# A change to a kernel

A Trainium2 kernel in Tile for eight cores. Each change is traced through the code before it is run; then its result is given, and at the end why.

## The inputs

From the reference program:

~~~python
D_MODEL = 1024
BATCH = 1
SEQ = 512
DEPTH = 1
PLE_DIM = 256
EPS = 1e-6
N_HEADS_MLA = 8
QK_NOPE_DIM = 64
QK_ROPE_DIM = 32
QK_HEAD_DIM = QK_NOPE_DIM + QK_ROPE_DIM
V_HEAD_DIM = 64
Q_LORA_RANK = 768
KV_LORA_RANK = 256
MLA_WIDTH = N_HEADS_MLA * V_HEAD_DIM
ROPE_BASE = 10000.0
Q_BLOCK = 128
HYENA_WIDTH = 512
FILTER_EMB_DIM = 33
FILTER_ORDER = 64
DECAY_TARGET = 1e-2
FAST_DECAY_PCT = 0.3
SLOW_DECAY_PCT = 1.5
MIX_WIDTH = MLA_WIDTH + HYENA_WIDTH
IN_PROJ_WIDTH = Q_LORA_RANK + KV_LORA_RANK + QK_ROPE_DIM + 3 * HYENA_WIDTH
D_FF = 2816
kernel_name = "hybrid_mla_hyena_convffn_ple_block"
_first_inputs = setup_float32
_narrow_inputs = setup_float32
~~~

## The kernel

This version passes the check below. Parts that the changes do not touch are left out, as marked.

~~~python
import math
from contextlib import ExitStack
import numpy as np
import ml_dtypes
import concourse.bass as bass
from concourse import mybir
BF = mybir.dt.bfloat16
F32 = mybir.dt.float32
HF = mybir.dt.float16
AF = mybir.ActivationFunctionType
OP = mybir.AluOpType
AX = mybir.AxisListType
MT = [(0, 128), (128, 128), (256, 96)]
GROUPS = [list(range(8))]
EPS = 1e-6
CORES = ("core_a", "core_b", "hbm")
def input_shard_spec():
    return {
        "p": (None, None, CORES, None),
        "w_uq": (None, None, CORES),
        "w_ukv": (None, None, CORES),
        "w_down": (None, CORES, None),
        "hyena_bias": (None, CORES),
    }
# ... lines 25 to 40 left out
    fb = np.linspace(1e-4, 15, 16, dtype=f32)
# ... lines 42 to 55 left out
def kernel(tc, ins, outs):
    nc = tc.nc
    V, S, G, T, Q = nc.vector, nc.scalar, nc.gpsimd, nc.tensor, nc.sync
    ds = bass.ds
    cf_np, dft_np, dfk_np, z_np, dec_np = _consts()
    cf_d = nc.inline_tensor(cf_np, name="cf_const")
    dft_d = nc.inline_tensor(dft_np, name="dft_const")
    dfk_d = nc.inline_tensor(dfk_np, name="dfk_const")
    z_d = nc.inline_tensor(z_np, name="z_const")
    dec_d = nc.inline_tensor(dec_np, name="dec_const")
    id_d = nc.inline_tensor(np.eye(128).astype(ml_dtypes.bfloat16), name="id_const")
    pid = Q.partition_id()
    with ExitStack() as es:
        sb = es.enter_context(tc.sbuf_pool(name="sb", bufs=1))
        pp = es.enter_context(tc.psum_pool(name="pp", bufs=1))
        ET = mybir.EngineType
        es.enter_context(tc.manual_schedule(engines={ET.PE, ET.Activation, ET.SP, ET.DVE, ET.Pool}))
        nps = [0]
        def ps(shape, dt=F32, tag="mm", bufs=6):
            nps[0] += 1
            return pp.tile(shape, dt, name=f"ps{nps[0]}", tag=tag, bufs=bufs)
        def pss(shape, dt=F32):
            return ps(shape, dt, tag="px", bufs=1)
        def st(shape, dt, name, tag=None, bufs=1):
            return sb.tile(shape, dt, name=name, tag=tag or name, bufs=bufs)
        def after(a, b, sync=True):
            tc.add_manual_dep(a.ins, b.ins.name, mybir.DependencyInfo(
                mybir.DependencyClass.Sync if sync else mybir.DependencyClass.NoSync, mybir.DependencyReason.DATA), reason="order")
# ... lines 84 to 86 left out
        warm_ps = ps([128, 512], tag="warm", bufs=1)
        def warm(n, cols=512):
            for _ in range(n):
                T.matmul(warm_ps[:, 0:cols], wm[:, 0:128], wm[:, 0:cols], start=True, stop=True)
        fst = st([128, 3, 64], BF, "fst")
        fwbd = st([128, 3, 128], F32, "fwbd")
        G.memset(fst[:, 0], 0.0)
        G.memset(fwbd[:], 0.0)
        ident = st([128, 128], BF, "ident")
        S.dma_start(out=ident[:], in_=id_d[:])
        for h in range(2):
            S.dma_start(out=fst[64 * h:64 * h + 33, 0], in_=ins["filt_w1"][0])
        fbr = st([4, 128], BF, "fbr")
        for j, nm in enumerate(["filt_b1", "filt_b2", "filt_b3", "filt_freq"]):
            G.dma_start(out=fbr[j:j + 1].rearrange("a (h b) -> a h b", h=2), in_=ins[nm][:, :].unsqueeze(1).broadcast_to([1, 2, 64]))
        for j in range(1, 3):
            for h in range(2):
# ... lines 104 to 108 left out
        ind = st([128, 2], BF, "ind")
# ... lines 110 to 112 left out
        ones_b = st([128, 128], BF, "ones_b")
# ... lines 114 to 117 left out
        ones_f = st([128, 128], F32, "ones_f")
# ... lines 119 to 123 left out
        W = ins["w_in"][0].rearrange("(t p) d -> p t d", p=128)
        xd = ins["x"][0].rearrange("(t p) d -> p t d", p=128)
        rmix = st([8, 128], BF, "rmix")
        Q.dma_start(out=rmix[:], in_=ins["norm_mix"][0].rearrange("(a b) -> a b", b=128))
        x_sb = st([128, 4, 1024], BF, "x_sb", tag="A8")
        w0 = st([128, 8, 128], BF, "w0")
        Q.dma_start(out=w0[:, :, 0:96], in_=W[:, :, ds(pid * 96, 96)])
        Q.dma_start(out=w0[:, :, 96:128], in_=W[:, :, ds(pid * 32 + 768, 32)])
        zT = st([128, 256], F32, "zT")
        for i in range(4):
            Q.dma_start(out=x_sb[:, i], in_=xd[:, i])
        gcb = st([128, 1], BF, "gcb")
        Q.dma_start(out=gcb[0:96], in_=ins["q_norm"][0][ds(pid * 96, 96)].rearrange("(a b) -> a b", b=1))
        Q.dma_start(out=gcb[96:128], in_=ins["kv_norm"][0][ds(pid * 32, 32)].rearrange("(a b) -> a b", b=1))
        wh = st([128, 8, 192], BF, "wh")
        for j in range(3):
            Q.dma_start(out=wh[:, :, 64 * j:64 * j + 64], in_=W[:, :, ds(pid * 64 + (1056 + 512 * j), 64)])
        Q.dma_start(out=zT[:], in_=z_d[:])
        wkp = st([128, 8, 32], BF, "wkp")
        Q.dma_start(out=wkp[:], in_=W[:, :, 1024:1056])
        grow = st([1, 192], BF, "grow")
        Q.dma_start(out=grow[:, 0:96], in_=ins["qk_norm_q"][:, :])
        Q.dma_start(out=grow[:, 96:192], in_=ins["qk_norm_k"][:, :])
        crow = st([4, 192], BF, "crow")
        Q.dma_start(out=crow[0:3].rearrange("a (j b) -> a j b", j=3),
                    in_=ins["short_conv_w"][0].rearrange("a (j b) -> a j b", j=3)[:, :, ds(pid * 64, 64)])
        Q.dma_start(out=crow[3:4].rearrange("a (j b) -> a j b", j=3),
                    in_=ins["short_conv_b"].rearrange("a (j b) -> a j b", j=3)[:, :, ds(pid * 64, 64)])
        frow = st([4, 2, 352], BF, "frow")
        Q.dma_start(out=frow[0:3], in_=ins["ffn_conv_w"][0].rearrange("a (j b) -> a j b", j=2)[:, :, ds(pid * 352, 352)])
        Q.dma_start(out=frow[3:4], in_=ins["ffn_conv_b"].rearrange("a (j b) -> a j b", j=2)[:, :, ds(pid * 352, 352)])
        cf = st([128, 256], F32, "cf")
        Q.dma_start(out=cf[:], in_=cf_d[:])
        wuq = st([96, 8, 96], BF, "wuq")
        Q.dma_start(out=wuq[:], in_=ins["w_uq"][0].rearrange("(r p) n -> p r n", p=96))
        wukv = st([128, 8, 128], BF, "wukv")
        Q.dma_start(out=wukv[96:128], in_=ins["w_ukv"][0].rearrange("(r p) n -> p r n", p=32))
# ... lines 161 to 174 left out
        U_ = ins["w_up"][0].rearrange("(t p) d -> p t d", p=128)
        def load(out, in_, dep=None):
            d = Q.dma_start(out=out, in_=in_)
            if dep is not None:
                after(d, dep)
        def loads_mid(dep):
            fo = ins["filt_w_out"][0].rearrange("p (j c) -> p j c", j=2)[:, :, ds(pid * 64, 64)]
            for h in range(2):
                load(fwo[64 * h:64 * h + 64, h].rearrange("p (j c) -> p j c", j=2), fo, dep)
            load(hb[:], ins["hyena_bias"][:, :])
            load(dec[:].rearrange("p a b c -> p (a b) c"), dec_d[:].rearrange("p a b c -> p (a b) c")[:, :, ds(pid * 64, 64)])
            for i in range(4):
                load(dfk[:, i], dfk_d[:, i])
            for i in range(4):
                load(dft[:, i], dft_d[:, i])
            load(rows[0:8, 0:64], ins["out_norm_hyena"][0].rearrange("(a b) -> a b", b=64))
            load(rows[0:8, 64:128], ins["out_norm_attn"][0].rearrange("(a b) -> a b", b=64))
            load(rows[8:16, :], ins["norm_ffn"][0].rearrange("(a b) -> a b", b=128))
            load(xblk[:], ins["x"][0][ds(pid * 64, 64), :])
            wo_a = ins["w_out"][0][0:512].rearrange("(r p) n -> p r n", p=64)
            wo_h = ins["w_out"][0][512:1024].rearrange("(r p) n -> p r n", p=64)
            for j in range(4):
                load(wout[64:128, 2 * j:2 * j + 2], wo_a[:, 2 * j:2 * j + 2])
                load(wout[0:64, 2 * j:2 * j + 2], wo_h[:, 2 * j:2 * j + 2])
            for j in range(2):
                load(wup[:, 0, 4 * j:4 * j + 4], U_[:, 4 * j:4 * j + 4, ds(pid * 352, 352)])
        def loads_late1(dep):
            for j in range(2):
                load(wup[:, 1, 4 * j:4 * j + 4], U_[:, 4 * j:4 * j + 4, ds(pid * 352 + 2816, 352)], dep)
            load(pblk[:], ins["p"][0, 0])
            load(prow[:], ins["ple_norm"][:, :])
            load(wple[:], ins["w_ple"][0].rearrange("(t p) n -> p t n", p=128))
        def loads_late2(dep):
            load(wdn[:, 0:2], ins["w_down"][0][0:256].rearrange("(t p) n -> p t n", p=128), dep)
            load(wdn[0:96, 2], ins["w_down"][0][256:352])
        nr = [0]
        def rsqrt(out, x, shape):
            nr[0] += 1
            k = nr[0]
            I32 = mybir.dt.int32
            ti = st(shape, I32, f"rsi{k}")
            yi = st(shape, I32, f"rsy{k}")
            tf = st(shape, F32, f"rst{k}")
            y = yi[:].bitcast(F32)
            ops = [lambda: V.tensor_scalar(ti[:], x.bitcast(I32), 1, None, op0=OP.logical_shift_right),
                   lambda: V.tensor_scalar(yi[:], ti[:], -1.0, float(0x5F3759DF), op0=OP.mult, op1=OP.add)]
            for it in range(2):
                o = out if it == 1 else y
                ops += [lambda: V.scalar_tensor_tensor(tf[:], y, -0.5, y, op0=OP.mult, op1=OP.mult),
                        lambda: V.tensor_tensor(tf[:], tf[:], x, op=OP.mult),
                        lambda o=o: V.scalar_tensor_tensor(o, tf[:], 1.5, y, op0=OP.add, op1=OP.mult)]
            return ops
        def weave(*lists):
            for k in range(max(len(l) for l in lists)):
                for l in lists:
                    if k < len(l):
                        l[k]()
        def conv3(out, dg, src):
            T.matmul(out(0, 512), dg(1), src(0, 512), start=True, stop=False)
            T.matmul(out(1, 512), dg(0), src(0, 511), start=False, stop=False)
            T.matmul(out(0, 511), dg(2), src(1, 512), start=False, stop=True)
        MAGIC = 12582912.0
        INV2PI = 1.0 / (2.0 * math.pi)
        hcur = [zT]
        fsc = st([128, 4], F32, "fsc")
        h3 = st([128, 256], BF, "h3")
        ftt = [st([128, 256], F32, f"ftt{j}", tag="ftt", bufs=2) for j in range(3)]
        ftm = [st([128, 256], F32, f"ftm{j}", tag="ftm", bufs=1) for j in range(3)]
        fh = [st([128, 256], F32, f"fh{j}") for j in range(2)]
        def filt_a(j):
            pf = ps([128, 256])
            T.matmul(pf[:], fwbd[:, j], hcur[0][:], start=True, stop=True)
            S.activation(ftt[j][:], pf[:], AF.Identity, scale=fsc[:, 3:4], bias=fsc[:, j:j + 1])
        def filt_b(j):
            V.tensor_scalar(ftm[j][:], ftt[j][:], MAGIC, MAGIC, op0=OP.add, op1=OP.subtract)
            V.tensor_tensor(ftt[j][:], ftt[j][:], ftm[j][:], op=OP.subtract)
        def filt_c(j):
            o = fh[j] if j < 2 else h3
            S.activation(o[:], ftt[j][:], AF.Sin, scale=2.0 * math.pi * (1 - 2e-7))
            hcur[0] = o
        ssx = st([128, 4], F32, "ssx")
        junk = st([128, 1024], BF, "junk", tag="f2k", bufs=8)
        def sq_x(i):
            S.activation(junk[:], x_sb[:, i], AF.Square, accum_out=ssx[:, i:i + 1])
        gmix = st([128, 8], F32, "gmix")
        gcf = st([128, 1], F32, "gcf")
        w0h = st([128, 8, 128], HF, "w0h")
        xT = st([128, 8, 512], BF, "xT")
        c_sb = st([128, 2, 256], HF, "c_sb")
        csq = st([128, 2, 256], BF, "csq")
        stt = st([128, 4, 2], F32, "stt")
        ident_f = st([128, 128], F32, "ident_f")
        warm(8)
        pr = pss([128, 8], BF)
        T.transpose(pr[:], rmix[:], ident[0:8, 0:8])
        V.tensor_copy(gmix[:], pr[:])
        V.tensor_copy(ident_f[:], ident[:])
        identh = st([128, 128], HF, "identh")
        V.tensor_copy(identh[:], ident[:])
        warm(2)
        pts, pcs = {}, {}
        def x_tr(i):
            pts[i] = ps([128, 8, 128], BF)
            for c in range(8):
                T.transpose(pts[i][:, c], x_sb[:, i, 128 * c:128 * c + 128], ident[:])
            V.tensor_copy(xT[:, 0:4, 128 * i:128 * i + 128], pts[i][:, 0:4])
            S.activation(xT[:, 4:8, 128 * i:128 * i + 128], pts[i][:, 4:8], AF.Copy)
        def x_mm(i):
            h = i // 2
            if i % 2 == 0:
                pcs[h] = ps([128, 2, 128])
            for c in range(8):
                T.matmul(pcs[h][:, i % 2], w0h[:, c], xT[:, c, 128 * i:128 * i + 128], start=(c == 0), stop=(c == 7))
            if i % 2:
                V.tensor_scalar(c_sb[:, h], pcs[h][:].rearrange("p a b -> p (a b)"), gcf[:], None, op0=OP.mult)
                S.activation(csq[:, h], pcs[h][:].rearrange("p a b -> p (a b)"), AF.Square)
        for hf in range(2):
            G.tensor_tensor(w0h[:, 4 * hf:4 * hf + 4], w0[:, 4 * hf:4 * hf + 4],
                            gmix[:, 4 * hf:4 * hf + 4].unsqueeze(2).broadcast_to([128, 4, 128]), op=OP.mult)
        sq_x(0)
        x_tr(0)
        x_tr(1)
        x_tr(2)
        x_mm(0)
        V.tensor_copy(gcf[:], gcb[:])
        x_mm(1)
        x_tr(3)
        x_mm(2)
        x_mm(3)
        warm(1)
        pst = pss([128, 4, 2])
        for i in range(4):
            T.matmul(pst[:, i], csq[:, i // 2, 128 * (i % 2):128 * (i % 2) + 128], ind[:], start=True, stop=True)
        V.tensor_copy(stt[:], pst[:])
        c_all = [st([128, 8, 256], HF, f"c_all{h}") for h in range(2)]
        st_all = st([128, 8, 8], F32, "st_all")
        whh = st([128, 8, 192], HF, "whh")
        wkph = st([128, 8, 32], HF, "wkph")
        sx = st([128, 4], F32, "sx")
        rx = st([128, 4], F32, "rx")
        dgx = st([128, 4, 128], F32, "dgx")
        sxe = st([128, 4], F32, "sxe")
        gqk = st([128, 192], F32, "gqk")
        cpar = st([128, 2, 4], F32, "cpar")
        rC = st([128, 2, 4, 32], F32, "rC")
        rS = st([128, 2, 4, 32], F32, "rS")
        gkk = st([128, 64], F32, "gkk")
        dgh = st([128, 2, 3, 128], BF, "dgh")
        rbc = st([128, 512], F32, "rbc", tag="f2k", bufs=8)
        with tc.collective(replica_groups=GROUPS, shared_outs=[c_all[0][:], c_all[1][:], st_all[:]], sems=3) as cc:
# ... lines 325 to 329 left out
            for h in range(2):
                G.tensor_copy(fwbd[64 * h:64 * h + 64, :, 64 * h:64 * h + 64], fst[64 * h:64 * h + 64])
            pfb = pss([128, 4], BF)
            T.transpose(pfb[:], fbr[:], ident[0:4, 0:4])
            fb = st([128, 4], F32, "fb")
            V.tensor_copy(fb[:], pfb[:])
            for i in range(1, 4):
                sq_x(i)
            for c in range(8):
                V.tensor_scalar(whh[:, c, 0:128], wh[:, c, 0:128], gmix[:, c:c + 1], None, op0=OP.mult)
                if c == 0:
                    V.tensor_scalar(fsc[:, 3:4], fb[:, 3:4], INV2PI, None, op0=OP.mult)
                if c == 3:
                    V.tensor_scalar(fsc[:, 0:3], fb[:, 0:3], fsc[:, 3:4], None, op0=OP.mult)
            V.tensor_tensor(wkph[:], wkp[:], gmix[:].unsqueeze(2).broadcast_to([128, 8, 32]), op=OP.mult)
            G.tensor_tensor(whh[:, :, 128:192], wh[:, :, 128:192], gmix[:].unsqueeze(2).broadcast_to([128, 8, 64]), op=OP.mult)
            filt_a(0)
            ph1 = ps([128, 512])
            for c in range(8):
                T.matmul(ph1[:], whh[:, c, 0:128], xT[:, c], start=(c == 0), stop=(c == 7))
            pg = pss([128, 192])
            T.matmul(pg[:], ones_b[0:1, :], grow[:], start=True, stop=True)
            S.activation(gqk[:], pg[:], AF.Copy)
            pr3 = pss([128, 2, 4], BF)
            T.transpose(pr3[:, 0], crow[:, 0:128], ident[0:4, 0:4])
            T.transpose(pr3[:, 1], crow[:, 64:192], ident[0:4, 0:4])
            V.tensor_copy(cpar[:], pr3[:])
            ph2 = ps([128, 512])
            for c in range(8):
                T.matmul(ph2[64:128], whh[:, c, 128:192], xT[:, c], start=(c == 0), stop=(c == 7))
            pkp = pss([128, 4, 32])
            for i in range(4):
                for c in range(8):
                    T.matmul(pkp[:, i], xT[:, c, 128 * i:128 * i + 128], wkph[:, c], start=(c == 0), stop=(c == 7))
            filt_b(0)
            filt_c(0)
            V.tensor_scalar(sx[:], ssx[:], 1.0 / 1024, EPS, op0=OP.mult, op1=OP.add)
            kp = st([128, 4, 32], F32, "kp")
            S.activation(kp[:], pkp[:], AF.Copy)
            skq = st([128, 4, 32], F32, "skq")
            S.activation(skq[:], pkp[:], AF.Square)
            weave(rsqrt(rx[:], sx[:], [128, 4]), [lambda: V.tensor_scalar(sxe[:], sx[:], EPS, None, op0=OP.mult)])
            for i in range(4):
                V.tensor_scalar(dgx[:, i], ident_f[:], rx[:, i:i + 1], None, op0=OP.mult)
            rope = cf[:].rearrange("p (i f) -> p i f", i=4)
            for a in (1, 0):
                gpe = gqk[:, 96 * a + 64:96 * a + 96]
                bq = lambda g, n: g.unsqueeze(1).broadcast_to([128, 4, n])
                G.tensor_tensor(rC[:, a], rope[:, :, 0:32], bq(gpe, 32), op=OP.mult)
                G.tensor_tensor(rS[:, a, :, 0:16], rope[:, :, 32:48], bq(gpe[:, 16:32], 16), op=OP.mult)
                G.tensor_tensor(rS[:, a, :, 16:32], rope[:, :, 48:64], bq(gpe[:, 0:16], 16), op=OP.mult)
            G.tensor_tensor(gkk[:], gqk[:, 0:64], gqk[:, 96:160], op=OP.mult)
            cc.wait_inc(s0, i0, acquire=[c_all[0][:]])
            cc.wait_inc(s1, i1, acquire=[c_all[1][:]])
            cc.wait_inc(s2, i2, acquire=[st_all[:]])
        def rope_of(E, dst, src, a, nm):
            kra = st([128, 4, 32], F32, f"ra{nm}")
            krb = st([128, 4, 32], F32, f"rb{nm}")
            E.tensor_tensor(kra[:], src, rC[:, a], op=OP.mult)
            E.tensor_tensor(krb[:, :, 0:16], src[:, :, 16:32], rS[:, a, :, 0:16], op=OP.mult)
            E.tensor_tensor(krb[:, :, 16:32], src[:, :, 0:16], rS[:, a, :, 16:32], op=OP.mult)
            E.tensor_tensor(dst, kra[:], krb[:], op=OP.add)
        fpar = st([128, 6, 4], F32, "fpar")
        dgf = st([128, 6, 3, 128], BF, "dgf")
        def dgf_make(m):
            cn = MT[m][1]
            for j in (m, m + 3):
                for k in range(3):
                    G.tensor_scalar(dgf[0:cn, j, k], ident[0:cn], fpar[0:cn, j, k:k + 1], None, op0=OP.mult)
        pkv = ps([128, 4, 128])
        pq = ps([128, 4, 96])
        for i in range(4):
            o = 128 * (i % 2)
            for r in range(8):
                T.matmul(pkv[:, i], c_all[i // 2][96:128, r, o:o + 128], wukv[96:128, r], start=(r == 0), stop=(r == 7))
        filt_a(1)
        for i in range(4):
# ... lines 407 to 409 left out
        pbc = pss([128, 512])
        for i in range(4):
            T.matmul(pbc[:, 128 * i:128 * i + 128], ones_f[:], dgx[:, i], start=True, stop=True)
        warm(3)
        sqk = st([128, 4, 64], F32, "sqk")
        sqq = st([128, 4, 96], F32, "sqq")
        S.activation(sqk[:], pkv[:, :, 0:64], AF.Square)
        S.activation(rbc[:], pbc[:], AF.Copy)
# ... lines 418 to 420 left out
        skp = st([128, 4], F32, "skp")
        rx2 = st([128, 4], F32, "rx2")
        ms = st([128, 4, 2], F32, "ms")
        mkv = st([128, 4], F32, "mkv")
        al = st([128, 4], F32, "al")
        mq = st([128, 4], F32, "mq")
        tm0 = st([128, 4], F32, "tm0")
        rxm = st([128, 4], F32, "rxm")
        s3 = st([128, 2, 4], F32, "s3")
        nk = st([128, 4], F32, "nk")
        akn = st([128, 4], F32, "akn")
        akp = st([128, 4], F32, "akp")
        nq = st([128, 4], F32, "nq")
        rqs = st([128, 4], F32, "rqs")
        qk = st([128, 2, 4, 96], HF, "qk")
        vt = st([128, 4, 64], HF, "vt")
        bc = lambda a, n: a.unsqueeze(2).broadcast_to([128, 4, n])
        V.tensor_reduce(ms[:], st_all[:].rearrange("p r (i k) -> p i k r", k=2), axis=AX.X, op=OP.add)
        V.tensor_reduce(skp[:], skq[:], axis=AX.X, op=OP.add)
        V.scalar_tensor_tensor(mkv[:], ms[:, :, 1], 1.0 / 256, sxe[:], op0=OP.mult, op1=OP.add)
        weave(rsqrt(al[:], mkv[:], [128, 4]), [
            lambda: V.tensor_tensor(rx2[:], rx[:], rx[:], op=OP.mult),
            lambda: V.scalar_tensor_tensor(mq[:], ms[:, :, 0], 1.0 / 768, sxe[:], op0=OP.mult, op1=OP.add),
            lambda: V.tensor_tensor(skp[:], skp[:], rx2[:], op=OP.mult),
            lambda: V.tensor_scalar(mq[:], mq[:], EPS, None, op0=OP.mult),
            lambda: V.tensor_scalar(skp[:], skp[:], 1.0 / 96, EPS, op0=OP.mult, op1=OP.add),
            lambda: filt_b(1),
            lambda: V.tensor_tensor(tm0[:], skp[:], mkv[:], op=OP.mult)])
        filt_c(1)
        V.tensor_reduce(s3[:, 1], sqk[:], axis=AX.X, op=OP.add)
        V.tensor_tensor(rxm[:], rx[:], al[:], op=OP.mult)
        V.scalar_tensor_tensor(nk[:], s3[:, 1], 1.0 / 96, tm0[:], op0=OP.mult, op1=OP.add)
        V.tensor_tensor(rxm[:], rxm[:], mkv[:], op=OP.mult)
        raq = st([128, 4, 32], F32, "raq")
        rbq = st([128, 4, 32], F32, "rbq")
        qpe = pq[:, :, 64:96]
        weave(rsqrt(akn[:], nk[:], [128, 4]), [
            lambda: V.tensor_tensor(qk[:, 0, :, 0:64], pq[:, :, 0:64], gkk[:].unsqueeze(1).broadcast_to([128, 4, 64]), op=OP.mult),
            lambda: V.tensor_tensor(raq[:], qpe, rC[:, 0], op=OP.mult),
            lambda: V.tensor_tensor(rbq[:, :, 0:16], qpe[:, :, 16:32], rS[:, 0, :, 0:16], op=OP.mult),
            lambda: V.tensor_tensor(rbq[:, :, 16:32], qpe[:, :, 0:16], rS[:, 0, :, 16:32], op=OP.mult)])
        filt_a(2)
        for i in range(4):
            S.activation(vt[:, i], pkv[:, i, 64:128], AF.Copy, scale=al[:, i:i + 1])
        V.tensor_tensor(qk[:, 0, :, 64:96], raq[:], rbq[:], op=OP.add)
# ... lines 466 to 468 left out
        u1 = st([128, 512], BF, "u1", tag="b1k", bufs=6)
        u2 = st([128, 512], BF, "u2", tag="b1k", bufs=6)
        qkT = st([96, 2, 512], HF, "qkT")
        filt_b(2)
        filt_c(2)
        S.preload_act_table_set("natural_log_exp_and_others")
        V.tensor_tensor(u1[:], ph1[:], rbc[:], op=OP.mult)
        V.tensor_tensor(u2[64:128], ph2[64:128], rbc[64:128], op=OP.mult)
        pt = [ps([96, 512], HF) for a in range(2)]
        for a in (0, 1):
            for i in range(4):
                T.transpose(pt[a][:, 128 * i:128 * i + 128], qk[:, a, i], identh[:])
        V.tensor_copy(qkT[:, 0], pt[0][:])
        S.activation(qkT[:, 1], pt[1][:], AF.Copy)
        V.tensor_reduce(s3[:, 0], sqq[:], axis=AX.X, op=OP.add)
        V.scalar_tensor_tensor(nq[:], s3[:, 0], 1.0 / 96, mq[:], op0=OP.mult, op1=OP.add)
        S.activation(rqs[:], nq[:], AF.Ln)
        S.activation(rqs[:], rqs[:], AF.Exp, scale=-0.5, bias=sclt[:])
        for j in range(2):
            for k in range(3):
                V.tensor_scalar(dgh[:, j, k], ident[:], cpar[:, j, k:k + 1], None, op0=OP.mult)
# ... lines 490 to 494 left out
        PT = st([128, 4, 512], HF, "PT")
        ymix = st([128, 512], BF, "ymix")
        pS = []
        def s_mm(i):
            p_ = ps([128, 512])
            T.matmul(p_[:], qkT[:, 0, 128 * i:128 * i + 128], qkT[:, 1], start=True, stop=True)
            pS.append(p_)
        def s_max(i):
            V.reduce_max(mx[:, i:i + 1], pS[i][:], axis=AX.X)
        def s_exp(i):
            V.tensor_scalar(nm[:, i:i + 1], mx[:, i:i + 1], rqs[:, i:i + 1], -1.0, op0=OP.mult, op1=OP.mult)
            S.activation(pe_[:, i], pS[i][:], AF.Exp, scale=rqs[:, i:i + 1], bias=nm[:, i:i + 1], accum_out=sm[:, i:i + 1])
        def p_norm(i):
            V.reciprocal(rs[:, i:i + 1], sm[:, i:i + 1])
            V.tensor_scalar(pe_[:, i], pe_[:, i], rs[:, i:i + 1], None, op0=OP.mult)
        def p_tr(i):
            pt = ps([128, 4, 128], HF)
            for j in range(4):
                T.transpose(pt[:, j], pe_[:, i, 128 * j:128 * j + 128], identh[:])
            return pt
        def p_ev(i, pt):
            if i % 2 == 0:
                V.tensor_copy(PT[:, :, 128 * i:128 * i + 128], pt[:])
            else:
                S.activation(PT[:, :, 128 * i:128 * i + 128], pt[:], AF.Copy)
        def p_pv(i):
            for j in range(4):
                T.matmul(pat[64:128, 128 * i:128 * i + 128], vt[:, j], PT[:, j, 128 * i:128 * i + 128], start=(j == 0), stop=(j == 3))
        for i in range(4):
            s_mm(i)
        pv1 = ps([128, 512])
        conv3(lambda a, b: pv1[:, a:b], lambda k: dgh[:, 0, k], lambda a, b: u1[:, a:b])
        pv2 = ps([128, 512])
        conv3(lambda a, b: pv2[64:128, a:b], lambda k: dgh[64:128, 1, k, 64:128], lambda a, b: u2[64:128, a:b])
# ... lines 529 to 531 left out
        vh = st([128, 512], F32, "vh", tag="f2k", bufs=8)
        S.activation(vh[64:128], pv2[64:128], AF.Identity, bias=cpar[64:128, 1, 3:4])
        pr4 = pss([128, 6, 4], BF)
        for gu in range(2):
            for m, (c0, cn) in enumerate(MT):
                T.transpose(pr4[0:cn, gu * 3 + m], frow[:, gu, c0:c0 + cn], ident[0:4, 0:4])
# ... lines 538 to 544 left out
        uu = st([128, 512], BF, "uu", tag="b1k", bufs=6)
        V.scalar_tensor_tensor(uu[64:128], pv1[64:128], cpar[64:128, 0, 3:4], vh[64:128], op0=OP.add, op1=OP.mult)
# ... lines 547 to 558 left out
        for m, (c0, cn) in enumerate(MT):
            V.tensor_copy(fpar[0:cn, m:6:3], pr4[0:cn, m:6:3])
        dgf_make(0)
# ... lines 562 to 604 left out
        py = ps([64, 512])
# ... lines 606 to 640 left out
        for hf in range(2):
            V.tensor_tensor(yn[:, 4 * hf:4 * hf + 4], yg[:, 4 * hf:4 * hf + 4], rn[:].unsqueeze(1).broadcast_to([128, 4, 64]), op=OP.mult)
        for hf in range(2):
# ... lines 644 to 647 left out
        for hf in range(2):
# ... lines 649 to 750 left out
        incs, pds = [], {}
        def down(c, ms):
            if 0 in ms:
                pds[c] = ps([128, 512])
            for m in ms:
                cn = MT[m][1]
                T.matmul(pds[c][:], wdn[0:cn, m, 128 * c:128 * c + 128], act[0:cn, m], start=(m == 0), stop=(m == 2))
        with tc.collective(replica_groups=GROUPS, shared_outs=[d[:] for d in dn], sems=4) as cc:
            def down_out(c):
                dst = part[:, c // 2, :, c % 2]
                pd = pds[c]
                if c % 2 == 0:
                    V.tensor_copy(dst, pd[:].rearrange("p (s t) -> p s t", s=8))
                else:
                    S.activation(dst, pd[:].rearrange("p (s t) -> p s t", s=8), AF.Copy)
                    k = c // 2
                    incs.append(cc.remote_dma_broadcast_einops(
                        dn[k][:].rearrange("p r a t -> p r (a t)"), part[:, k].rearrange("p s a t -> p s (a t)"),
                        remote_sem=cc.sems[k], rearrange="R p S f -> S p R f"))
# ... lines 770 to 785 left out
        def dn_sum(k):
            for r in range(8):
                T.matmul(px[:, 2 * k:2 * k + 2], ident[:], dn[k][:, r], start=False, stop=(r == 7), skip_group_check=True)
            V.tensor_copy(x2[:, 2 * k:2 * k + 2], px[:, 2 * k:2 * k + 2])
        def gate(k):
            for c in (2 * k, 2 * k + 1):
                for hf in range(2):
                    T.matmul(pgt[64 * hf:64 * hf + 64], x2[:, c], wgt[:, c, 512 * hf:512 * hf + 512], start=(c == 0), stop=(c == 7))
                hf = c // 4
                T.matmul(pxt[64 * hf:64 * hf + 64, 128 * (c % 4):128 * (c % 4) + 128], x2[:, c], ident[:], start=True, stop=True)
# ... lines 796 to 817 left out
        for hf in range(2):
            Q.dma_start(out=od[hf], in_=fin[64 * hf:64 * hf + 64])
~~~

## The check

Each version is built for the chip and then run in the instruction-level simulator with its race detector on. The run must end, and the outputs must be finite and agree with the reference within bounds. A version can fail by a data race, a semaphore race, a deadlock, NaN or inf, wrong values, a read of memory that it has not written, or a refusal by the build. The simulator fills memory that was never written with NaN and refuses most reads of bytes that still belong to an earlier tile. Tile gives a tile its slot at its first write; tiles of one tag take their slots in the order in which the code first writes them, while other ready work may be reordered; a deadlock over slots is found when the kernel is built.

## Change 1, to the kernel above

~~~diff
--- before.py
+++ after.py
@@ -94,11 +94,16 @@
         G.memset(fwbd[:], 0.0)
         ident = st([128, 128], BF, "ident")
         S.dma_start(out=ident[:], in_=id_d[:])
-        for h in range(2):
-            S.dma_start(out=fst[64 * h:64 * h + 33, 0], in_=ins["filt_w1"][0])
         fbr = st([4, 128], BF, "fbr")
         for j, nm in enumerate(["filt_b1", "filt_b2", "filt_b3", "filt_freq"]):
             G.dma_start(out=fbr[j:j + 1].rearrange("a (h b) -> a h b", h=2), in_=ins[nm][:, :].unsqueeze(1).broadcast_to([1, 2, 64]))
+        grow = st([1, 192], BF, "grow")
+        G.dma_start(out=grow[:, 0:96], in_=ins["qk_norm_q"][:, :])
+        G.dma_start(out=grow[:, 96:192], in_=ins["qk_norm_k"][:, :])
+        zT = st([128, 256], F32, "zT")
+        for h in range(2):
+            S.dma_start(out=fst[64 * h:64 * h + 33, 0], in_=ins["filt_w1"][0])
+        S.dma_start(out=zT[:], in_=z_d[:])
         for j in range(1, 3):
             for h in range(2):
                 S.dma_start(out=fst[64 * h:64 * h + 64, j], in_=ins[f"filt_w{j + 1}"][0])
@@ -129,31 +134,26 @@
         w0 = st([128, 8, 128], BF, "w0")
         Q.dma_start(out=w0[:, :, 0:96], in_=W[:, :, ds(pid * 96, 96)])
         Q.dma_start(out=w0[:, :, 96:128], in_=W[:, :, ds(pid * 32 + 768, 32)])
-        zT = st([128, 256], F32, "zT")
         for i in range(4):
             Q.dma_start(out=x_sb[:, i], in_=xd[:, i])
         gcb = st([128, 1], BF, "gcb")
         Q.dma_start(out=gcb[0:96], in_=ins["q_norm"][0][ds(pid * 96, 96)].rearrange("(a b) -> a b", b=1))
         Q.dma_start(out=gcb[96:128], in_=ins["kv_norm"][0][ds(pid * 32, 32)].rearrange("(a b) -> a b", b=1))
-        wh = st([128, 8, 192], BF, "wh")
-        for j in range(3):
-            Q.dma_start(out=wh[:, :, 64 * j:64 * j + 64], in_=W[:, :, ds(pid * 64 + (1056 + 512 * j), 64)])
-        Q.dma_start(out=zT[:], in_=z_d[:])
-        wkp = st([128, 8, 32], BF, "wkp")
-        Q.dma_start(out=wkp[:], in_=W[:, :, 1024:1056])
-        grow = st([1, 192], BF, "grow")
-        Q.dma_start(out=grow[:, 0:96], in_=ins["qk_norm_q"][:, :])
-        Q.dma_start(out=grow[:, 96:192], in_=ins["qk_norm_k"][:, :])
         crow = st([4, 192], BF, "crow")
         Q.dma_start(out=crow[0:3].rearrange("a (j b) -> a j b", j=3),
                     in_=ins["short_conv_w"][0].rearrange("a (j b) -> a j b", j=3)[:, :, ds(pid * 64, 64)])
         Q.dma_start(out=crow[3:4].rearrange("a (j b) -> a j b", j=3),
                     in_=ins["short_conv_b"].rearrange("a (j b) -> a j b", j=3)[:, :, ds(pid * 64, 64)])
+        wh = st([128, 8, 192], BF, "wh")
+        for j in range(3):
+            Q.dma_start(out=wh[:, :, 64 * j:64 * j + 64], in_=W[:, :, ds(pid * 64 + (1056 + 512 * j), 64)])
+        wkp = st([128, 8, 32], BF, "wkp")
+        Q.dma_start(out=wkp[:], in_=W[:, :, 1024:1056])
+        cf = st([128, 256], F32, "cf")
+        Q.dma_start(out=cf[:], in_=cf_d[:])
         frow = st([4, 2, 352], BF, "frow")
         Q.dma_start(out=frow[0:3], in_=ins["ffn_conv_w"][0].rearrange("a (j b) -> a j b", j=2)[:, :, ds(pid * 352, 352)])
         Q.dma_start(out=frow[3:4], in_=ins["ffn_conv_b"].rearrange("a (j b) -> a j b", j=2)[:, :, ds(pid * 352, 352)])
-        cf = st([128, 256], F32, "cf")
-        Q.dma_start(out=cf[:], in_=cf_d[:])
         wuq = st([96, 8, 96], BF, "wuq")
         Q.dma_start(out=wuq[:], in_=ins["w_uq"][0].rearrange("(r p) n -> p r n", p=96))
         wukv = st([128, 8, 128], BF, "wukv")
@@ -245,9 +245,9 @@
             pf = ps([128, 256])
             T.matmul(pf[:], fwbd[:, j], hcur[0][:], start=True, stop=True)
             S.activation(ftt[j][:], pf[:], AF.Identity, scale=fsc[:, 3:4], bias=fsc[:, j:j + 1])
-        def filt_b(j):
-            V.tensor_scalar(ftm[j][:], ftt[j][:], MAGIC, MAGIC, op0=OP.add, op1=OP.subtract)
-            V.tensor_tensor(ftt[j][:], ftt[j][:], ftm[j][:], op=OP.subtract)
+        def filt_b(j, E=V):
+            E.tensor_scalar(ftm[j][:], ftt[j][:], MAGIC, MAGIC, op0=OP.add, op1=OP.subtract)
+            E.tensor_tensor(ftt[j][:], ftt[j][:], ftm[j][:], op=OP.subtract)
         def filt_c(j):
             o = fh[j] if j < 2 else h3
             S.activation(o[:], ftt[j][:], AF.Sin, scale=2.0 * math.pi * (1 - 2e-7))
@@ -256,7 +256,7 @@
         junk = st([128, 1024], BF, "junk", tag="f2k", bufs=8)
         def sq_x(i):
             S.activation(junk[:], x_sb[:, i], AF.Square, accum_out=ssx[:, i:i + 1])
-        gmix = st([128, 8], F32, "gmix")
+        gmix = st([128, 8], BF, "gmix")
         gcf = st([128, 1], F32, "gcf")
         w0h = st([128, 8, 128], HF, "w0h")
         xT = st([128, 8, 512], BF, "xT")
@@ -264,21 +264,41 @@
         csq = st([128, 2, 256], BF, "csq")
         stt = st([128, 4, 2], F32, "stt")
         ident_f = st([128, 128], F32, "ident_f")
+        identh = st([128, 128], HF, "identh")
+        gqk = st([128, 192], F32, "gqk")
+        fb = st([128, 4], F32, "fb")
+        cpar = st([128, 2, 4], F32, "cpar")
+        fpar = st([128, 6, 4], F32, "fpar")
+        sx = st([128, 4], F32, "sx")
+        rx = st([128, 4], F32, "rx")
+        sxe = st([128, 4], F32, "sxe")
+        dgx = st([128, 4, 128], F32, "dgx")
+        whh = st([128, 8, 192], HF, "whh")
+        wkph = st([128, 8, 32], HF, "wkph")
         warm(8)
         pr = pss([128, 8], BF)
         T.transpose(pr[:], rmix[:], ident[0:8, 0:8])
         V.tensor_copy(gmix[:], pr[:])
         V.tensor_copy(ident_f[:], ident[:])
-        identh = st([128, 128], HF, "identh")
         V.tensor_copy(identh[:], ident[:])
+        V.tensor_tensor(w0h[:], w0[:], gmix[:].unsqueeze(2).broadcast_to([128, 8, 128]), op=OP.mult)
         warm(2)
+        sm1 = pss([128, 512])
+        T.matmul(sm1[:, 0:192], ones_b[0:1, :], grow[:], start=True, stop=True)
+        T.matmul(sm1[:, 192:196], fbr[:], ident[0:4, 0:4], start=True, stop=True)
+        V.tensor_copy(fb[:], sm1[:, 192:196])
+        V.tensor_copy(gqk[:], sm1[:, 0:192])
+        V.tensor_scalar(fsc[:, 3:4], fb[:, 3:4], INV2PI, None, op0=OP.mult)
+        for h in range(2):
+            G.tensor_copy(fwbd[64 * h:64 * h + 64, :, 64 * h:64 * h + 64], fst[64 * h:64 * h + 64])
+        V.tensor_scalar(fsc[:, 0:3], fb[:, 0:3], fsc[:, 3:4], None, op0=OP.mult)
         pts, pcs = {}, {}
         def x_tr(i):
             pts[i] = ps([128, 8, 128], BF)
             for c in range(8):
                 T.transpose(pts[i][:, c], x_sb[:, i, 128 * c:128 * c + 128], ident[:])
-            V.tensor_copy(xT[:, 0:4, 128 * i:128 * i + 128], pts[i][:, 0:4])
-            S.activation(xT[:, 4:8, 128 * i:128 * i + 128], pts[i][:, 4:8], AF.Copy)
+            for hf in range(2):
+                V.tensor_copy(xT[:, 4 * hf:4 * hf + 4, 128 * i:128 * i + 128], pts[i][:, 4 * hf:4 * hf + 4])
         def x_mm(i):
             h = i // 2
             if i % 2 == 0:
@@ -288,34 +308,34 @@
             if i % 2:
                 V.tensor_scalar(c_sb[:, h], pcs[h][:].rearrange("p a b -> p (a b)"), gcf[:], None, op0=OP.mult)
                 S.activation(csq[:, h], pcs[h][:].rearrange("p a b -> p (a b)"), AF.Square)
-        for hf in range(2):
-            G.tensor_tensor(w0h[:, 4 * hf:4 * hf + 4], w0[:, 4 * hf:4 * hf + 4],
-                            gmix[:, 4 * hf:4 * hf + 4].unsqueeze(2).broadcast_to([128, 4, 128]), op=OP.mult)
+        warm(1)
+        x_tr(0)
         sq_x(0)
-        x_tr(0)
+        warm(1, 256)
         x_tr(1)
+        sq_x(1)
+        filt_a(0)
+        filt_b(0, G)
+        x_mm(0)
         x_tr(2)
-        x_mm(0)
         V.tensor_copy(gcf[:], gcb[:])
         x_mm(1)
+        filt_c(0)
+        sq_x(2)
         x_tr(3)
         x_mm(2)
+        sq_x(3)
         x_mm(3)
-        warm(1)
-        pst = pss([128, 4, 2])
+        filt_a(1)
+        sm2 = pss([128, 512])
         for i in range(4):
-            T.matmul(pst[:, i], csq[:, i // 2, 128 * (i % 2):128 * (i % 2) + 128], ind[:], start=True, stop=True)
-        V.tensor_copy(stt[:], pst[:])
+            T.matmul(sm2[:, 2 * i:2 * i + 2], csq[:, i // 2, 128 * (i % 2):128 * (i % 2) + 128], ind[:], start=True, stop=True)
+        for j in range(2):
+            T.matmul(sm2[:, 8 + 4 * j:12 + 4 * j], crow[:, 64 * j:64 * j + 128], ident[0:4, 0:4], start=True, stop=True)
+        V.tensor_copy(stt[:].rearrange("p a b -> p (a b)"), sm2[:, 0:8])
+        V.tensor_copy(cpar[:].rearrange("p a b -> p (a b)"), sm2[:, 8:16])
         c_all = [st([128, 8, 256], HF, f"c_all{h}") for h in range(2)]
         st_all = st([128, 8, 8], F32, "st_all")
-        whh = st([128, 8, 192], HF, "whh")
-        wkph = st([128, 8, 32], HF, "wkph")
-        sx = st([128, 4], F32, "sx")
-        rx = st([128, 4], F32, "rx")
-        dgx = st([128, 4, 128], F32, "dgx")
-        sxe = st([128, 4], F32, "sxe")
-        gqk = st([128, 192], F32, "gqk")
-        cpar = st([128, 2, 4], F32, "cpar")
         rC = st([128, 2, 4, 32], F32, "rC")
         rS = st([128, 2, 4, 32], F32, "rS")
         gkk = st([128, 64], F32, "gkk")
@@ -327,58 +347,61 @@
             i1 = cc.remote_dma_broadcast_einops(c_all[1][:], c_sb[:, 1], remote_sem=s1, repeat="R p f -> S p R f")
             i2 = cc.remote_dma_broadcast_einops(st_all[:], stt[:].rearrange("p a b -> p (a b)"), remote_sem=s2, repeat="R p f -> S p R f")
             loads_mid(cc.last_trigger)
-            for h in range(2):
-                G.tensor_copy(fwbd[64 * h:64 * h + 64, :, 64 * h:64 * h + 64], fst[64 * h:64 * h + 64])
-            pfb = pss([128, 4], BF)
-            T.transpose(pfb[:], fbr[:], ident[0:4, 0:4])
-            fb = st([128, 4], F32, "fb")
-            V.tensor_copy(fb[:], pfb[:])
-            for i in range(1, 4):
-                sq_x(i)
-            for c in range(8):
-                V.tensor_scalar(whh[:, c, 0:128], wh[:, c, 0:128], gmix[:, c:c + 1], None, op0=OP.mult)
-                if c == 0:
-                    V.tensor_scalar(fsc[:, 3:4], fb[:, 3:4], INV2PI, None, op0=OP.mult)
-                if c == 3:
-                    V.tensor_scalar(fsc[:, 0:3], fb[:, 0:3], fsc[:, 3:4], None, op0=OP.mult)
-            V.tensor_tensor(wkph[:], wkp[:], gmix[:].unsqueeze(2).broadcast_to([128, 8, 32]), op=OP.mult)
+            V.tensor_tensor(whh[:, :, 0:128], wh[:, :, 0:128], gmix[:].unsqueeze(2).broadcast_to([128, 8, 128]), op=OP.mult)
             G.tensor_tensor(whh[:, :, 128:192], wh[:, :, 128:192], gmix[:].unsqueeze(2).broadcast_to([128, 8, 64]), op=OP.mult)
-            filt_a(0)
+            V.tensor_scalar(sx[:], ssx[:], 1.0 / 1024, EPS, op0=OP.mult, op1=OP.add)
+            weave(rsqrt(rx[:], sx[:], [128, 4]), [
+                lambda: V.tensor_scalar(sxe[:], sx[:], EPS, None, op0=OP.mult),
+                lambda: filt_b(1),
+                lambda: V.tensor_tensor(wkph[:], wkp[:], gmix[:].unsqueeze(2).broadcast_to([128, 8, 32]), op=OP.mult)])
+            filt_c(1)
+            for i in range(4):
+                V.tensor_scalar(dgx[:, i], ident_f[:], rx[:, i:i + 1], None, op0=OP.mult)
+            warm(1)
             ph1 = ps([128, 512])
             for c in range(8):
                 T.matmul(ph1[:], whh[:, c, 0:128], xT[:, c], start=(c == 0), stop=(c == 7))
-            pg = pss([128, 192])
-            T.matmul(pg[:], ones_b[0:1, :], grow[:], start=True, stop=True)
-            S.activation(gqk[:], pg[:], AF.Copy)
-            pr3 = pss([128, 2, 4], BF)
-            T.transpose(pr3[:, 0], crow[:, 0:128], ident[0:4, 0:4])
-            T.transpose(pr3[:, 1], crow[:, 64:192], ident[0:4, 0:4])
-            V.tensor_copy(cpar[:], pr3[:])
-            ph2 = ps([128, 512])
-            for c in range(8):
-                T.matmul(ph2[64:128], whh[:, c, 128:192], xT[:, c], start=(c == 0), stop=(c == 7))
             pkp = pss([128, 4, 32])
             for i in range(4):
                 for c in range(8):
                     T.matmul(pkp[:, i], xT[:, c, 128 * i:128 * i + 128], wkph[:, c], start=(c == 0), stop=(c == 7))
-            filt_b(0)
-            filt_c(0)
-            V.tensor_scalar(sx[:], ssx[:], 1.0 / 1024, EPS, op0=OP.mult, op1=OP.add)
+            filt_a(2)
             kp = st([128, 4, 32], F32, "kp")
             S.activation(kp[:], pkp[:], AF.Copy)
             skq = st([128, 4, 32], F32, "skq")
             S.activation(skq[:], pkp[:], AF.Square)
-            weave(rsqrt(rx[:], sx[:], [128, 4]), [lambda: V.tensor_scalar(sxe[:], sx[:], EPS, None, op0=OP.mult)])
+            filt_b(2)
+            filt_c(2)
+            pbc = ps([128, 512])
             for i in range(4):
-                V.tensor_scalar(dgx[:, i], ident_f[:], rx[:, i:i + 1], None, op0=OP.mult)
+                T.matmul(pbc[:, 128 * i:128 * i + 128], ones_f[:], dgx[:, i], start=True, stop=True)
+            S.activation(rbc[:], pbc[:], AF.Copy)
+            S.preload_act_table_set("natural_log_exp_and_others")
+            ph2 = ps([128, 512])
+            for c in range(8):
+                T.matmul(ph2[64:128], whh[:, c, 128:192], xT[:, c], start=(c == 0), stop=(c == 7))
+            sm3 = pss([128, 6, 4])
+            for gu in range(2):
+                for m, (c0, cn) in enumerate(MT):
+                    T.matmul(sm3[0:cn, gu * 3 + m], frow[:, gu, c0:c0 + cn], ident[0:4, 0:4], start=True, stop=True)
+            u1 = st([128, 512], BF, "u1", tag="b1k", bufs=6)
+            u2 = st([128, 512], BF, "u2", tag="b1k", bufs=6)
+            V.tensor_tensor(u1[:], ph1[:], rbc[:], op=OP.mult)
+            for m, (c0, cn) in enumerate(MT):
+                V.tensor_copy(fpar[0:cn, m:6:3], sm3[0:cn, m:6:3])
             rope = cf[:].rearrange("p (i f) -> p i f", i=4)
-            for a in (1, 0):
+            def rope_tab(a):
                 gpe = gqk[:, 96 * a + 64:96 * a + 96]
                 bq = lambda g, n: g.unsqueeze(1).broadcast_to([128, 4, n])
                 G.tensor_tensor(rC[:, a], rope[:, :, 0:32], bq(gpe, 32), op=OP.mult)
                 G.tensor_tensor(rS[:, a, :, 0:16], rope[:, :, 32:48], bq(gpe[:, 16:32], 16), op=OP.mult)
                 G.tensor_tensor(rS[:, a, :, 16:32], rope[:, :, 48:64], bq(gpe[:, 0:16], 16), op=OP.mult)
+            rope_tab(1)
+            rope_tab(0)
             G.tensor_tensor(gkk[:], gqk[:, 0:64], gqk[:, 96:160], op=OP.mult)
+            for j in range(2):
+                for k in range(3):
+                    G.tensor_scalar(dgh[:, j, k], ident[:], cpar[:, j, k:k + 1], None, op0=OP.mult)
             cc.wait_inc(s0, i0, acquire=[c_all[0][:]])
             cc.wait_inc(s1, i1, acquire=[c_all[1][:]])
             cc.wait_inc(s2, i2, acquire=[st_all[:]])
@@ -389,7 +412,6 @@
             E.tensor_tensor(krb[:, :, 0:16], src[:, :, 16:32], rS[:, a, :, 0:16], op=OP.mult)
             E.tensor_tensor(krb[:, :, 16:32], src[:, :, 0:16], rS[:, a, :, 16:32], op=OP.mult)
             E.tensor_tensor(dst, kra[:], krb[:], op=OP.add)
-        fpar = st([128, 6, 4], F32, "fpar")
         dgf = st([128, 6, 3, 128], BF, "dgf")
         def dgf_make(m):
             cn = MT[m][1]
@@ -402,19 +424,18 @@
             o = 128 * (i % 2)
             for r in range(8):
                 T.matmul(pkv[:, i], c_all[i // 2][96:128, r, o:o + 128], wukv[96:128, r], start=(r == 0), stop=(r == 7))
-        filt_a(1)
         for i in range(4):
             o = 128 * (i % 2)
             for r in range(8):
                 T.matmul(pq[:, i], c_all[i // 2][0:96, r, o:o + 128], wuq[:, r], start=(r == 0), stop=(r == 7))
-        pbc = pss([128, 512])
-        for i in range(4):
-            T.matmul(pbc[:, 128 * i:128 * i + 128], ones_f[:], dgx[:, i], start=True, stop=True)
+        pv1 = ps([128, 512])
+        conv3(lambda a, b: pv1[:, a:b], lambda k: dgh[:, 0, k], lambda a, b: u1[:, a:b])
+        pv2 = ps([128, 512])
+        conv3(lambda a, b: pv2[64:128, a:b], lambda k: dgh[64:128, 1, k, 64:128], lambda a, b: u2[64:128, a:b])
         warm(3)
         sqk = st([128, 4, 64], F32, "sqk")
         sqq = st([128, 4, 96], F32, "sqq")
         S.activation(sqk[:], pkv[:, :, 0:64], AF.Square)
-        S.activation(rbc[:], pbc[:], AF.Copy)
         S.activation(sqq[:], pq[:], AF.Square)
         krp = st([128, 4, 32], F32, "krp")
         rope_of(G, krp[:], kp[:], 1, "k")
@@ -435,58 +456,56 @@
         qk = st([128, 2, 4, 96], HF, "qk")
         vt = st([128, 4, 64], HF, "vt")
         bc = lambda a, n: a.unsqueeze(2).broadcast_to([128, 4, n])
+        V.tensor_tensor(u2[64:128], ph2[64:128], rbc[64:128], op=OP.mult)
         V.tensor_reduce(ms[:], st_all[:].rearrange("p r (i k) -> p i k r", k=2), axis=AX.X, op=OP.add)
         V.tensor_reduce(skp[:], skq[:], axis=AX.X, op=OP.add)
         V.scalar_tensor_tensor(mkv[:], ms[:, :, 1], 1.0 / 256, sxe[:], op0=OP.mult, op1=OP.add)
-        weave(rsqrt(al[:], mkv[:], [128, 4]), [
-            lambda: V.tensor_tensor(rx2[:], rx[:], rx[:], op=OP.mult),
-            lambda: V.scalar_tensor_tensor(mq[:], ms[:, :, 0], 1.0 / 768, sxe[:], op0=OP.mult, op1=OP.add),
-            lambda: V.tensor_tensor(skp[:], skp[:], rx2[:], op=OP.mult),
-            lambda: V.tensor_scalar(mq[:], mq[:], EPS, None, op0=OP.mult),
-            lambda: V.tensor_scalar(skp[:], skp[:], 1.0 / 96, EPS, op0=OP.mult, op1=OP.add),
-            lambda: filt_b(1),
-            lambda: V.tensor_tensor(tm0[:], skp[:], mkv[:], op=OP.mult)])
-        filt_c(1)
+        V.tensor_tensor(rx2[:], rx[:], rx[:], op=OP.mult)
+        V.scalar_tensor_tensor(mq[:], ms[:, :, 0], 1.0 / 768, sxe[:], op0=OP.mult, op1=OP.add)
+        V.tensor_tensor(skp[:], skp[:], rx2[:], op=OP.mult)
+        V.tensor_scalar(mq[:], mq[:], EPS, None, op0=OP.mult)
+        V.tensor_scalar(skp[:], skp[:], 1.0 / 96, EPS, op0=OP.mult, op1=OP.add)
+        V.tensor_tensor(tm0[:], skp[:], mkv[:], op=OP.mult)
+        lkv = st([128, 4], F32, "lkv")
+        ial = st([128, 4], F32, "ial")
+        S.activation(lkv[:], mkv[:], AF.Ln)
+        S.activation(al[:], lkv[:], AF.Exp, scale=-0.5)
+        S.activation(ial[:], lkv[:], AF.Exp, scale=0.5)
+        S.activation(sqk[:], pkv[:, :, 0:64], AF.Square)
+        V.tensor_tensor(rxm[:], rx[:], ial[:], op=OP.mult)
         V.tensor_reduce(s3[:, 1], sqk[:], axis=AX.X, op=OP.add)
-        V.tensor_tensor(rxm[:], rx[:], al[:], op=OP.mult)
         V.scalar_tensor_tensor(nk[:], s3[:, 1], 1.0 / 96, tm0[:], op0=OP.mult, op1=OP.add)
-        V.tensor_tensor(rxm[:], rxm[:], mkv[:], op=OP.mult)
+        S.activation(sqq[:], pq[:], AF.Square)
+        S.activation(akn[:], nk[:], AF.Ln)
+        S.activation(akn[:], akn[:], AF.Exp, scale=-0.5)
         raq = st([128, 4, 32], F32, "raq")
         rbq = st([128, 4, 32], F32, "rbq")
         qpe = pq[:, :, 64:96]
-        weave(rsqrt(akn[:], nk[:], [128, 4]), [
-            lambda: V.tensor_tensor(qk[:, 0, :, 0:64], pq[:, :, 0:64], gkk[:].unsqueeze(1).broadcast_to([128, 4, 64]), op=OP.mult),
-            lambda: V.tensor_tensor(raq[:], qpe, rC[:, 0], op=OP.mult),
-            lambda: V.tensor_tensor(rbq[:, :, 0:16], qpe[:, :, 16:32], rS[:, 0, :, 0:16], op=OP.mult),
-            lambda: V.tensor_tensor(rbq[:, :, 16:32], qpe[:, :, 0:16], rS[:, 0, :, 16:32], op=OP.mult)])
-        filt_a(2)
-        for i in range(4):
-            S.activation(vt[:, i], pkv[:, i, 64:128], AF.Copy, scale=al[:, i:i + 1])
-        V.tensor_tensor(qk[:, 0, :, 64:96], raq[:], rbq[:], op=OP.add)
+        V.tensor_tensor(qk[:, 0, :, 0:64], pq[:, :, 0:64], gkk[:].unsqueeze(1).broadcast_to([128, 4, 64]), op=OP.mult)
+        V.tensor_tensor(raq[:], qpe, rC[:, 0], op=OP.mult)
         V.tensor_tensor(akp[:], akn[:], rxm[:], op=OP.mult)
         V.tensor_tensor(qk[:, 1, :, 0:64], pkv[:, :, 0:64], bc(akn[:], 64), op=OP.mult)
         V.tensor_tensor(qk[:, 1, :, 64:96], krp[:], bc(akp[:], 32), op=OP.mult)
-        u1 = st([128, 512], BF, "u1", tag="b1k", bufs=6)
-        u2 = st([128, 512], BF, "u2", tag="b1k", bufs=6)
+        V.tensor_tensor(rbq[:, :, 0:16], qpe[:, :, 16:32], rS[:, 0, :, 0:16], op=OP.mult)
+        V.tensor_tensor(rbq[:, :, 16:32], qpe[:, :, 0:16], rS[:, 0, :, 16:32], op=OP.mult)
+        V.tensor_tensor(qk[:, 0, :, 64:96], raq[:], rbq[:], op=OP.add)
+        V.tensor_reduce(s3[:, 0], sqq[:], axis=AX.X, op=OP.add)
+        for i in range(4):
+            S.activation(vt[:, i], pkv[:, i, 64:128], AF.Copy, scale=al[:, i:i + 1])
+        vh = st([128, 512], F32, "vh", tag="f2k", bufs=8)
+        S.activation(vh[64:128], pv2[64:128], AF.Identity, bias=cpar[64:128, 1, 3:4])
         qkT = st([96, 2, 512], HF, "qkT")
-        filt_b(2)
-        filt_c(2)
-        S.preload_act_table_set("natural_log_exp_and_others")
-        V.tensor_tensor(u1[:], ph1[:], rbc[:], op=OP.mult)
-        V.tensor_tensor(u2[64:128], ph2[64:128], rbc[64:128], op=OP.mult)
-        pt = [ps([96, 512], HF) for a in range(2)]
-        for a in (0, 1):
+        pt = {}
+        for a in (1, 0):
+            pt[a] = ps([96, 512], HF)
             for i in range(4):
                 T.transpose(pt[a][:, 128 * i:128 * i + 128], qk[:, a, i], identh[:])
+        S.activation(qkT[:, 1], pt[1][:], AF.Copy)
+        V.scalar_tensor_tensor(nq[:], s3[:, 0], 1.0 / 96, mq[:], op0=OP.mult, op1=OP.add)
         V.tensor_copy(qkT[:, 0], pt[0][:])
-        S.activation(qkT[:, 1], pt[1][:], AF.Copy)
-        V.tensor_reduce(s3[:, 0], sqq[:], axis=AX.X, op=OP.add)
-        V.scalar_tensor_tensor(nq[:], s3[:, 0], 1.0 / 96, mq[:], op0=OP.mult, op1=OP.add)
         S.activation(rqs[:], nq[:], AF.Ln)
         S.activation(rqs[:], rqs[:], AF.Exp, scale=-0.5, bias=sclt[:])
-        for j in range(2):
-            for k in range(3):
-                V.tensor_scalar(dgh[:, j, k], ident[:], cpar[:, j, k:k + 1], None, op0=OP.mult)
+        dgf_make(0)
         mx = st([128, 4], F32, "mx")
         nm = st([128, 4], F32, "nm")
         sm = st([128, 4], F32, "sm")
@@ -522,19 +541,11 @@
                 T.matmul(pat[64:128, 128 * i:128 * i + 128], vt[:, j], PT[:, j, 128 * i:128 * i + 128], start=(j == 0), stop=(j == 3))
         for i in range(4):
             s_mm(i)
-        pv1 = ps([128, 512])
-        conv3(lambda a, b: pv1[:, a:b], lambda k: dgh[:, 0, k], lambda a, b: u1[:, a:b])
-        pv2 = ps([128, 512])
-        conv3(lambda a, b: pv2[64:128, a:b], lambda k: dgh[64:128, 1, k, 64:128], lambda a, b: u2[64:128, a:b])
+        uu = st([128, 512], BF, "uu", tag="b1k", bufs=6)
         s_max(0)
         s_max(1)
         s_exp(0)
-        vh = st([128, 512], F32, "vh", tag="f2k", bufs=8)
-        S.activation(vh[64:128], pv2[64:128], AF.Identity, bias=cpar[64:128, 1, 3:4])
-        pr4 = pss([128, 6, 4], BF)
-        for gu in range(2):
-            for m, (c0, cn) in enumerate(MT):
-                T.transpose(pr4[0:cn, gu * 3 + m], frow[:, gu, c0:c0 + cn], ident[0:4, 0:4])
+        V.scalar_tensor_tensor(uu[64:128], pv1[64:128], cpar[64:128, 0, 3:4], vh[64:128], op0=OP.add, op1=OP.mult)
         phf = ps([128, 4, 2, 64])
         for i in range(4):
             T.matmul(phf[:, i].rearrange("p a b -> p (a b)"), h3[:, 128 * (i % 2):128 * (i % 2) + 128], fwo[:, i // 2], start=True, stop=(i > 0))
@@ -542,8 +553,6 @@
                 T.matmul(phf[:, i, 0], e0[:], hb[:], start=False, stop=True)
         s_exp(1)
         s_max(2)
-        uu = st([128, 512], BF, "uu", tag="b1k", bufs=6)
-        V.scalar_tensor_tensor(uu[64:128], pv1[64:128], cpar[64:128, 0, 3:4], vh[64:128], op0=OP.add, op1=OP.mult)
         put = ps([128, 4, 64], BF)
         for i in range(4):
             T.transpose(put[:, i], uu[64:128, 128 * i:128 * i + 128], ident[64:128, 64:128])
@@ -556,9 +565,6 @@
         G.tensor_tensor(hsd[:, 0], hd[:, :, 0], hd[:, :, 1], op=OP.add)
         G.tensor_tensor(hsd[:, 1], hd[:, :, 0], hd[:, :, 1], op=OP.subtract)
         s_max(3)
-        for m, (c0, cn) in enumerate(MT):
-            V.tensor_copy(fpar[0:cn, m:6:3], pr4[0:cn, m:6:3])
-        dgf_make(0)
         uT = st([128, 4, 64], BF, "uT")
         V.tensor_copy(uT[:], put[:])
         s_exp(3)
~~~

### Trace

1. Hunks in order.
   - Loads: `grow` (now on the Pool queue), `fst[:,0]` and `zT` (now on the Activation queue) move. `crow`, `wh`, `wkp`, `cf` and `frow` swap places on the SP queue.
   - `filt_b` gains an engine argument.
   - `gmix` becomes bf16. Several tiles are declared earlier under the same names.
   - `w0h` is made by one DVE multiply. `sm1` (tag px) gathers the `grow` and `fbr` products. `fwbd` copies and `fsc` move before the x loop.
   - `x_tr` evacuates on DVE only. `filt_a(0)`, `filt_b(0, G)`, `filt_c(0)`, `filt_a(1)` and the `sq_x` calls move into the x loop. `sm2` (px) holds the stats and `cpar`.
   - In the collective: `whh` and `wkph` as broadcasts, `filt_b(1)`, `filt_a(2)`, `pbc` (now tag mm), `ph2`, `sm3` (px), `u1`, `u2` declared, `fpar`, `dgh` on Pool.
   - After it: `pv1` and `pv2` convolutions move ahead of the attention statistics. The `u2` multiply moves to after `bc`. Two rsqrts become Ln/Exp on Activation. `sqk` and `sqq` are written twice.
   - `pt` becomes a dict written in order 1, 0. `dgf_make(0)`, `vh` and `uu` move up. The old convolutions and `pr4` go.

2. Moved loads: does each byte come under its name before use? `zT` is loaded by `S.dma_start(out=zT[:], in_=z_d[:])` and first read by `filt_a(0)`. `fst[:, 0]` is cleared by `G.memset(fst[:, 0], 0.0)` before the two 33-row DMAs, so rows 33 to 63 and 97 to 127 are zero. `grow` is filled by two Pool DMAs before `T.matmul(sm1[:, 0:192], ones_b[0:1, :], grow[:]...)`. `crow[0:3]` and `crow[3:4]` precede `sm2`. The loads close.

3. `gmix` in bf16: does it lose value? `pr` is a bf16 transpose of the bf16 `rmix`, and `V.tensor_copy(gmix[:], pr[:])` keeps it. The new consumers are all `tensor_tensor` broadcasts of [128, 8]. The Pool one reads only SBUF (`wh`, `gmix`). No precision is lost.

4. `sm1`, `sm2`, `sm3`: one bank each. `sm1` uses columns 0:192 and 192:196, each a single start/stop matmul, so a later `start` clearing the bits of the bank leaves data that never accumulates again. The Trainium skill, on PSUM, states that `first_mm` clears bits and not data. `sm2` runs [128,2] four times into 0:8 and [128,4] twice into 8:16, the sum being 16 columns, matching `sm2[:, 0:8]` and `sm2[:, 8:16]`. `sm3` writes rows 0:cn of column m and m+3, and the copies read exactly `sm3[0:cn, m:6:3]`. For m=2 cn=96 on both sides.

5. The px slot, with one buffer: `pr`, `sm1`, `sm2`, `pkp`, `sm3`. `sm1` is released by the `fb` and `gqk` copies; `sm2` by `stt` and `cpar`; `pkp` by `kp` and `skq` on Activation. `sm3` follows `ph2` on PE, and the Activation reads of `pkp` stand before `rbc`. None of those evacuations waits on a PE instruction that stands behind the next px tile's first write. No cycle appears there.

6. The filter chain: `filt_a(0)` reads `zT`, `filt_c(0)` sets `hcur` to `fh[0]` before `filt_a(1)`, and `filt_c(1)` sets `fh[1]` before `filt_a(2)`. `ftt` has 2 buffers: ftt2's first write comes in `filt_a(2)`, after `filt_c(0)` read ftt0. `ftm` has 1: ftm1 is written after `filt_b(0, G)` consumed ftm0, ftm2 after `filt_b(1)`. `filt_b(0, G)` touches SBUF only; fp32 is legal there. `fsc` is complete before `filt_a(0)`.

7. The mm slots, 6 banks. Order: pts0, pts1, pf0, pcs0, pts2, pts3, pcs1, pf1, ph1, pf2, pbc, ph2, pkv, pq, pv1, pv2, pt1, pt0, then four scores. At `pv2` the tiles that may still live are ph2, pkv, pq, pv1, pv2, five, because `u1` released ph1 and `rbc` released pbc. `pt[1]` makes six. `pt[0]` needs one more; ph2's only reader is the DVE multiply into `u2`, issued early in the DVE sequence. So the slots by themselves do not block, subject to that multiply being able to run.

8. That multiply leads to the question: who writes `u2` before the convolution reads it? In the collective block there are
   `u2 = st([128, 512], BF, "u2", tag="b1k", bufs=6)` and
   `V.tensor_tensor(u1[:], ph1[:], rbc[:], op=OP.mult)`.
   Only `u1` is written. Next, after `pq`, stand
   `conv3(lambda a, b: pv1[:, a:b], ... u1[:, a:b])`, whose source is written, and
   `conv3(lambda a, b: pv2[64:128, a:b], lambda k: dgh[64:128, 1, k, 64:128], lambda a, b: u2[64:128, a:b])`.
   The first write of `u2` is
   `V.tensor_tensor(u2[64:128], ph2[64:128], rbc[64:128], op=OP.mult)`, which stands after `bc = lambda`, that is after `conv3`, `warm(3)`, `rope_of` and the statistics declarations.

9. The three trips of that `conv3`: matmul 1 reads `u2[64:128, 0:512]`, matmul 2 reads `u2[64:128, 0:511]`, matmul 3 reads `u2[64:128, 1:512]`. Every column on partitions 64 to 127 is read with no earlier write. Could an omitted line write it? `u2` is created inside the hunk, and the lines from its creation to the `conv3` are in the diff in full apart from the short stretch around `dgf_make`, whose printed body names only `dgf`, `ident` and `fpar`. None writes `u2`.

10. Can dependency tracking turn this round? Dependencies follow program order, so a write after the read is a write-after-read edge: the multiply waits for the convolution, not the reverse. Besides, the engines are under `manual_schedule`, so PE keeps the written order. The tile gets its slot only at its first write, so at the read no bytes belong to `u2` at all. The access is to unowned, unwritten memory on any schedule. In the earlier text both multiplies preceded both convolutions; the move of `pv2` left the `u2` multiply behind.

11. Remaining places. `dgh` is written by Pool from `cpar` before the convolutions. `sqk` and `sqq` are written twice with the same values, ordered on Activation. `ial = exp(0.5 ln mkv)` equals the old `al * mkv`, both sqrt(mkv), so `rxm` keeps its meaning. `pt[1]` and `pt[0]` are first written in the order they are made. `uu` reads `pv1` and `vh`, both written earlier. `fpar` is complete before `dgf_make(0)`. No second fault appears.

12. Weighing: the only finding is step 9, and it is certain on every schedule. It comes before any comparison of values, since the read itself of `u2` has no written bytes behind it; were it let through, NaN would follow in `pv2` and `vh`. A slot cycle is a lesser possibility, as the write waiting on the read is only a normal reader edge. The forecast is a failure by a read of memory never written.

Verdict before the run: it reads memory that it has not written, or goes out of bounds (chance of passing: 3 in 100).

### Result

The version read memory that it had not written, or went out of bounds.

~~~text
concourse.bass_interp.WorkerFailure: Worker process crashed during simulation: 2 (exit code 1), 3 (exit code 1), 4 (exit code 1), 5 (exit code 1), 6 (exit code 1), 7 (exit code 1), 8 (exit code 1)
Worker 2 raised RuntimeError: Attempt to read data for sbuf tensor u2_497 (id: 89) accessed memory that's uninitialized
(The other workers' errors are in this exception's `raised`, and on stderr.)
~~~

## Trying a fix

Steps 8 and 9 found this fault: `u2_497` (id 89), named in Worker 2's error, is the `u2` that the `pv2` convolution reads before its only write. The multiply has to precede it; beside the `u1` multiply, its inputs `ph2` and `rbc` are already written.

~~~diff
--- before.py
+++ after.py
@@ -388,4 +388,5 @@
             u2 = st([128, 512], BF, "u2", tag="b1k", bufs=6)
             V.tensor_tensor(u1[:], ph1[:], rbc[:], op=OP.mult)
+            V.tensor_tensor(u2[64:128], ph2[64:128], rbc[64:128], op=OP.mult)
             for m, (c0, cn) in enumerate(MT):
                 V.tensor_copy(fpar[0:cn, m:6:3], sm3[0:cn, m:6:3])
@@ -457,5 +458,4 @@
         vt = st([128, 4, 64], HF, "vt")
         bc = lambda a, n: a.unsqueeze(2).broadcast_to([128, 4, n])
-        V.tensor_tensor(u2[64:128], ph2[64:128], rbc[64:128], op=OP.mult)
         V.tensor_reduce(ms[:], st_all[:].rearrange("p r (i k) -> p i k r", k=2), axis=AX.X, op=OP.add)
         V.tensor_reduce(skp[:], skq[:], axis=AX.X, op=OP.add)
~~~

The multiply writes partitions 64 to 127 and all 512 columns, exactly what the three matmuls read. On DVE it waits only for `ph2` and `rbc`, neither of which needs `fpar` or a later DVE write, so no slot cycle opens; `ph2` is released earlier and the tile count stays the same. `u1` and `u2` keep their slot order. The remaining risk is a second fault behind this one, in the moved filter chain, left-out lines or the values. Chance of passing: 87 in 100.

The patched version passed the check.

The pass confirms that the misplaced multiply was the fault and that no second failure stood behind it; the patched version was not run on a chip. The patch cures the fault by giving the convolution a real producer. It gives up only the late place of the `u2` multiply; the early convolutions stay. Any place after `rbc` and `ph2` and ahead of the `pv2` convolution would supply the same order.

## Why change 1 failed

The deciding rule, that most reads of unwritten bytes, this matmul's read of `u2` among them, are refused, comes from the checker. Tile takes dependencies from the order of the code, so a later write can only be held behind the read. Before the change both multiplies stood above both convolutions, and that order protected these lines.

A chip would be harmed too, by the code's own order: the matmuls would take whatever the memory held, and `pv2`, then `vh` and `uu`, would be wrong (not run).

The trace in hindsight. The forecast was right, and steps 8 and 9 decided it.

Step 9 is false in one detail: besides the stretch around `dgf_make`, the head of `rope_of` also lies outside the diff's hunks. Both are printed in the kernel above and neither writes `u2`, so its conclusion stands. Step 7 leaves its slot question open, subject to the multiply being able to run. The failing version was built and reached the simulator, and a deadlock over slots is found when the kernel is built, so its slots did not block either. The patched version passes with the same mm allocation order.

The patched version keeps the places listed in step 11 and passes, which agrees with its finding of no second fault.

To carry over. When a reordering moves a consumer such as the `pv2` convolution earlier, check for each operand that the writes of the bytes it reads still stand above the new read in code order, since Tile orders a later write after the read.
